# A change to a kernel

A Trainium2 kernel in raw Bass. Each change is traced through the code before it is run; then its result is given, and at the end why.

## The inputs

From the reference program:

~~~python
D_MODEL = 1024
BATCH = 1
SEQ = 256
DEPTH = 1
N_HEADS_DIL = 6
N_HEADS_MOBA = 6
N_HEADS_MEM = 4
N_HEADS_MIX = N_HEADS_DIL + N_HEADS_MOBA + N_HEADS_MEM
HEAD_DIM = D_MODEL // N_HEADS_MIX
W_DIL = N_HEADS_DIL * HEAD_DIM
W_MOBA = N_HEADS_MOBA * HEAD_DIM
W_MEM = N_HEADS_MEM * HEAD_DIM
MIX_WIDTH = W_DIL + W_MOBA + W_MEM
IN_WIDTH = 3 * W_DIL + 3 * W_MOBA + W_MEM
DIL_CONFIGS = ((128, 1), (512, 4), (2048, 16))
BAND_BLOCK = 128
MOBA_BLOCK = 256
MOBA_TOPK = 3
MOBA_QBLOCK = 128
MEM_LEN = 256
PEER_HEADS = 8
PEER_NKEYS = 128
PEER_EXPERTS = PEER_NKEYS * PEER_NKEYS
PEER_TOPK = 16
PEER_DKEY = 256
PEER_CHUNK = 128
RMS_EPS = 1e-6
NEG_INF = -1e30
DEPTH_2 = 2
CHUNK = 64
Q_BLOCK = 128
EPS = 1e-6
HEAD_DIM_2 = 64
FOX_HEADS = 8
FOX_W = FOX_HEADS * HEAD_DIM_2
SB_HEADS = 8
SB_W = SB_HEADS * HEAD_DIM_2
MLA_HEADS = 8
MLA_Q_RANK = 384
MLA_KV_RANK = 256
MLA_NOPE = 64
MLA_ROPE = 32
MLA_V = 64
MLA_W = MLA_HEADS * MLA_V
ROPE_BASE = 10000.0
N_BRANCH = 3
def setup_inputs(seed=0):
    out = dict(first_inputs(seed))
    for name, value in second_inputs(seed + 1).items():
        if name != "x":
            out[name + "_2"] = value
    return out
def setup_inputs(seed=0):
    import zlib
    import numpy as np
    out = dict(_drawn_inputs(seed))
    spreads = {}
    factors = {'qg_dil': 4.753,
     'kg_dil': 4.646,
     'qg_moba': 3.911,
     'kg_moba': 4.167,
     'qg_mem': 4.331,
     'kg_mem': 3.908,
     'g_memtok': 3.229,
     'og_dil': 3.725,
     'og_moba': 3.534,
     'og_mem': 4.26,
     'g_ffn': 2.944,
     'g_mix_2': 2.832,
     'b_ada_2': 5.403,
     'g_mla_q_2': 8.0,
     'w_mla_uq_2': 2.874,
     'g_mla_kv_2': 8.0}
    for name, (base, spread) in spreads.items():
        noise = np.random.default_rng([zlib.crc32(name.encode()), seed]).standard_normal(out[name].shape)
        drawn = base * np.exp(spread * noise) if base else spread * noise
        out[name] = jnp.asarray(drawn.astype(out[name].dtype))
    for name, factor in factors.items():
        out[name] = (out[name] * factor).astype(out[name].dtype)
    return out
~~~

## The kernel

This version passes the check below. Parts that the changes do not touch are left out, as marked.

~~~python
import math
from contextlib import ExitStack
import numpy as np
import concourse.bass as bass
from concourse import mybir
F32 = mybir.dt.float32
F32R = mybir.dt.float32r
U32 = mybir.dt.uint32
I32 = mybir.dt.int32
ALU = mybir.AluOpType
ACT = mybir.ActivationFunctionType
AX_X = mybir.AxisListType.X
P = 128
D = 1024
DC = D // P
S = 256
# ... lines 17 to 19 left out
SCALE = 1.0 / math.sqrt(HD)
MLA_SCALE = 96 ** -0.5
NLAYER = 2
FT = 22
NKEY = 128
LOWEST = -3.0e38
RING = 6
# ... lines 27 to 33 stand in the diff
S_V = S_MEM + MEM_K
S_MEM_V = S_V + W_IN_V // 2
S_VM = S_MEM_V + MEM_V
S_OUT1 = S_VM + W_IN_V // 2
# ... lines 38 to 44 stand in the diff
LAYER_ROWS = [r + j for r, n in ((R_QL, 3), (R_KVL, 2), (R_F, 1), (R_KR, 2), (R_FQK, 8), (R_FV, 4),
                                 (R_SQK, L_SLOTS - R_SQK)) for j in range(n)]
# ... lines 47 to 49 left out
assert S_LAYER % RING == 0 and L_SLOTS % RING == 0
# ... lines 51 to 53 left out
assert len(FIRST_ROWS) == S_OUT1
T_QK, T_MEM, T_V, T_MEM_V, T_VM, T_PQ, T_KEYS, T_LAYER = (
# ... lines 56 to 62 stand in the diff
    return 32 if h // 2 == L_F else 512
LT_QL, LT_KVL, LT_F, LT_KR, LT_FQK, LT_FV, LT_SQK, LT_SV, LT_UQ, LT_UK, LT_UV, LT_GATE, L_TILES = (
    int(x) for x in np.cumsum([0, 3, 2, 1, 2, 8, 2, 8, 2, 8, 4, 2, 24]))
assert L_TILES % 2 == 0
W_MIX, W_FFN, L_WIDE = 0, 1, 2
# ... lines 68 to 81 left out
C_ONES, C_BONES, C_IDENT, C_TRI, C_CAUS, C_CHNK, C_SB01, C_SBNEG, C_IOTA, C_IOTA16, C_INV, C_KEEP = (
# ... lines 83 to 131 left out
def build(nc, stream, consts, early, vecs, x_in, mem_in, keys_in, pos_in, cond_in, sel_in, ada_in, out):
    with ExitStack() as ctx:
        def sb(name, shape, dt=F32):
            return ctx.enter_context(nc.sbuf_tensor(name, shape, dt))
        def sem(name):
            return ctx.enter_context(nc.semaphore(name))
        ring = sb("ring", [P, RING, 1024])
        xT = sb("xT", [P, DC, S])
        uT_at = nc.sbuf_base
        uT = sb("uT", [P, DC, S])
        cst = sb("cst", [P, C_KEEP])
# ... lines 143 to 150 left out
        u_hi = nc.alloc_sbuf_tensor_at("u_hi", [P, DC, S], F32R, offset=sq_at)
        u_lo = nc.alloc_sbuf_tensor_at("u_lo", [P, DC, S], F32R, offset=uT_at)
        part_hi = sb("part_hi", [P, 4, 512], F32R)
        lo_at = nc.sbuf_base
        part_lo = sb("part_lo", [P, 4, 512], F32R)
# ... lines 156 to 178 left out
        cut = Cut()
# ... lines 180 to 185 left out
        bias = cut(12, 384)
# ... lines 187 to 191 left out
        oT = cut(8, S)
        ada_early = cut(8, D)
        cut = Cut()
        cut.at = AHEAD * S
        qry_at = cut.at
        qry = cut(16, S)
        keysT = cut(16, 128)
        query_end = cut.at
        cut.at = qry_at
# ... lines 201 to 204 left out
        cut.at = query_end
# ... lines 206 to 218 left out
        G = arena[:, :].rearrange("p (i t) -> p i t", i=NKEY)
# ... lines 220 to 224 left out
        cut = Cut()
        cut.at = shared_end
# ... lines 227 to 256 left out
        assert cut.at <= NKEY * S
# ... lines 258 to 262 left out
        f_hi = nc.alloc_sbuf_tensor_at("f_hi", [P, DC, FW], F32R, offset=arena_at + 4 * gates_at)
        f_lo = nc.alloc_sbuf_tensor_at("f_lo", [P, DC, FW], F32R, offset=arena_at + 4 * (gates_at + DC * FW))
# ... lines 265 to 271 stand in the diff
        EXP_AT, TURN_AT, LAST_LOWS = AHEAD - 9, AHEAD - 3, 6
        bank = [ctx.enter_context(nc.psum_tensor(f"bank{i}", [P, 512], F32)) for i in range(8)]
        ONES = cst[:, C_ONES:C_ONES + P]
        BONES = cst[:, C_BONES:C_BONES + P]
        IDENT = cst[:, C_IDENT:C_IDENT + P]
        TRI = cst[:, C_TRI:C_TRI + P]
        loaded = [sem(f"slot{i}_loaded") for i in range(RING)]
# ... lines 279 to 286 left out
        pos_loaded = sem("pos_loaded")
        keys_loaded = sem("keys_loaded")
# ... lines 289 to 305 left out
        p_normed = sem("mixed_normed_chunk_ready")
# ... lines 307 to 310 left out
        tile_full = sem("tile_full")
        tile_out = sem("tile_evicted")
# ... lines 313 to 333 left out
        pg_out = sem("pick_grid_evicted")
        ada_loaded = [sem(f"ada_late{i}_loaded") for i in range(6)]
# ... lines 336 to 342 stand in the diff
        rows_set = sem("forget_rows_of_ones_set")
        cum_moved = sem("forget_sums_moved")
# ... lines 345 to 351 left out
        turn_ready = sem("angles_ready")
# ... lines 353 to 395 left out
        def _(sp):
            for k in range(4):
                sp.dma_start(xT[:, 2 * k:2 * k + 2, :], x_in[:, 2 * k:2 * k + 2, :]).then_inc(x_loaded[k], 16)
            for s in range(2):
                sp.dma_start(ring[:, s, :], stream[s]).then_inc(loaded[s], 16)
            sp.dma_start(memT, mem_in).then_inc(mem_loaded, 16)
            for s in range(2, RING):
                sp.dma_start(ring[:, s, :], stream[s]).then_inc(loaded[s], 16)
            sp.dma_start(erl, early).then_inc(early_loaded, 16)
            sp.dma_start(cst[:, 512:C_KEEP], consts[:, 512:C_KEEP]).then_inc(cst_loaded, 16)
            sp.dma_start(cond[:, :], cond_in).then_inc(cond_loaded, 16)
            sp.dma_start(pos_i[:, :], pos_in).then_inc(pos_loaded, 16)
            nfirst = (S_PEER // RING) - 1
            for n in range(RING, 5 * RING):
                sp.wait_ge(slot_begun, n + 2 - RING)
                row = FIRST_ROWS[n] if n < S_OUT1 else n
                sp.dma_start(ring[:, n % RING, :], stream[row]).then_inc(loaded[n % RING], 16)
            with sp.Fori(5, 1 + nfirst) as it:
                for s in range(RING):
                    sp.wait_ge(slot_begun, it * RING + (s + 2 - RING))
                    sp.dma_start(ring[:, s, :], stream[it * RING + s]).then_inc(loaded[s], 16)
            sp.wait_ge(mix_taken, M_OUT1)
            sp.dma_start(keysT, keys_in).then_inc(keys_loaded, 16)
            def refill(it, s, row):
                sp.wait_ge(slot_begun, it * RING + (s + 2 - RING))
                sp.dma_start(ring[:, s, :], stream[row]).then_inc(loaded[s], 16)
# ... lines 422 to 445 left out
            with sp.Fori(0, NLAYER) as l:
                for n in range(L_SLOTS):
                    sp.wait_ge(slot_begun, l * L_SLOTS + (S_LAYER + n + 2 - RING))
                    sp.dma_start(ring[:, n % RING, :], stream[l * L_SLOTS + (S_LAYER + LAYER_ROWS[n])])\
                        .then_inc(loaded[n % RING], 16)
            for pair in range(4):
                sp.wait_ge(fin_ready, pair * 2 + 2)
                sp.dma_start(out[:, pair * 2:pair * 2 + 2, :], uT[:, pair * 2:pair * 2 + 2, :]).then_inc(stored, 16)
            sp.wait_ge(stored, 64)
        @block.tensor
        def _(pe):
            def slot(n, uses=0):
                pe.wait_ge(loaded[n % RING], (uses + (n // RING + 1)) * 16)
                return ring[:, n % RING, :]
            def free_bank(t, more=0):
                if not isinstance(more, int) or t >= 2:
                    pe.wait_ge(tile_out, more + (t - 1))
                return bank[t % 2]
            def linear(n, t, src, kc, uses=0, more=0, width=P, fresh=None):
                w = slot(n, uses)
                b = free_bank(t, more)
                for c in range(kc):
                    if fresh is not None:
                        pe.wait_ge(fresh[0], fresh[1] + (c + 1))
                    m = pe.matmul(b[0:width, 0:S], w[:, c * width:(c + 1) * width], src[:, c, :],
                                  start=c == 0, stop=c == kc - 1)
                    if c == 0:
                        m.then_inc(slot_begun, 1)
                m.then_inc(tile_full, 1)
                return m
# ... lines 476 to 548 left out
            def project_values(kind):
                n, t, src, per, width = pieces[kind]
# ... lines 551 to 553 left out
                if k == 0:
                    pe.wait_ge(tile_out, t)
# ... lines 556 to 562 left out
                if c == DC - 1:
                    m.then_inc(tile_full, 2)
# ... lines 565 to 570 left out
            for a in range(16 + 3):
# ... lines 572 to 585 left out
                if 0 <= a - 3:
                    if a - 3 in (0, 6, 10):
                        pe.wait_ge(tile_out, {0: T_V, 6: T_MEM_V, 10: T_VM}[a - 3] + 2)
# ... lines 589 to 606 left out
            pe.wait_ge(tile_out, T_PQ)
# ... lines 608 to 612 left out
            for j in range(4, 8):
                mix_part(j, PAIR_CHUNK, True, True)
                for c in {4: (), 5: (0, 1), 6: (2, 3), 7: (4, 5)}[j]:
# ... lines 616 to 633 stand in the diff
                    cc = (h % 2) * 4 + c
                    hi = part_hi[:, h % 4, c * width:(c + 1) * width]
                    lo = part_lo[:, h % 4, c * width:(c + 1) * width]
                    o, first, last = outs(cc)
                    if fresh is not None:
                        pe.wait_ge(fresh[0], fresh[1] + (cc + 1))
                    m = pe.matmul(o, hi, u(cc), start=first, stop=False, **flags)
                    if c == 0 and h % 2 == 0:
                        m.then_inc(slot_begun, 1)
                    m = pe.matmul(o, hi, l(cc), start=False, stop=False, **flags)
                    if c == 0:
                        m.then_inc(half_begun, 1)
                    m = pe.matmul(o, lo, u(cc), start=False, stop=last, **flags)
# ... lines 647 to 670 stand in the diff
                expert_act(i, i, 0)
            with pe.Fori(1, AHEAD // 6 - 1) as it:
# ... lines 673 to 714 left out
            for l in range(NLAYER):
                uses, tiles = l * (L_SLOTS // RING), l * L_TILES
                before, wide = l * L_HALVES + PEER_HALVES, l * (L_WIDE * DC)
# ... lines 718 to 722 left out
                def project(n, t, fresh=None, width=P):
# ... lines 724 to 727 left out
                    m.then_inc(tile_full, 1)
                def project_tokens(n, t):
                    pe.wait_ge(tile_out, tiles + (T_LAYER + t))
                    for c in range(DC):
                        h = 2 * n + c
                        pe.wait_ge(lo_ready, before + (h + 1))
                        hi, lo = part_hi[:, h % 4, :], part_lo[:, h % 4, :]
                        for tt in range(2):
# ... lines 736 to 740 left out
                            if tt == 0:
                                m.then_inc(half_begun, 1)
                            m = pe.matmul(o, u_hi[:, c, rows], lo, start=False, stop=c == DC - 1)
                    m.then_inc(tile_full, 2)
# ... lines 745 to 767 left out
                for j in range(8):
# ... lines 769 to 775 left out
                    m.then_inc(tile_full, 1)
                for j in range(4):
# ... lines 778 to 784 left out
                    m.then_inc(tile_full, 1)
# ... lines 786 to 789 left out
                def gate_logits(j):
# ... lines 791 to 794 left out
                    m.then_inc(tile_full, 1)
# ... lines 796 to 880 left out
                before = l * L_HALVES + (PEER_HALVES + LH_FFN)
# ... lines 882 to 888 left out
                def ffn_up(f, k, more, before, fresh=None):
                    if f >= 2:
                        pe.wait_ge(silu_done, more + (f - 1))
                    ffn_in(k, 2 * (f % 2), before, fresh).then_inc(g_full, 1)
                    if f >= 2:
                        pe.wait_ge(h_ready, more + (f - 1))
                    ffn_in(k + 1, 1 + 2 * (f % 2), before).then_inc(up_full, 1)
# ... lines 896 to 919 left out
        def _(act):
            def evict(t, dst, more=0, func=ACT.Copy, scale=1.0, bias=0.0, width=S, rows=P, cols=None):
                act.wait_ge(tile_full, more + (t + 1))
                src = bank[t % 2][0:rows, 0:width]
                return act.activation(dst, src, func, scale=scale, bias=bias).then_inc(tile_out, 1)
            def square(dst, src, scale=D ** -0.5):
                return act.activation(dst, src, ACT.Square, scale=scale)
            def root_of(dst, src, scale=1.0):
                return act.activation(dst, src, ACT.Sqrt, scale=scale, bias=small[:, 0:1])
            act.dma_start(cst[:, 0:512], consts[:, 0:512]).then_inc(ones_loaded, 16)
# ... lines 930 to 938 left out
            act.wait_ge(mem_loaded, 16)
            for c in range(DC):
# ... lines 941 to 949 stand in the diff
                if p >= 1:
                    act.wait_ge(pnorm_ready, p)
                act.activation(root[:, :], bank[6 + p % 2][:, :], ACT.Sqrt, scale=1.0 / HD,
                               bias=small[:, 0:1]).then_inc(proot_ready, 1)
# ... lines 954 to 965 left out
            def exps(a):
# ... lines 967 to 970 left out
                for qt in range(2):
                    lo, hi = (0, w) if qt == 0 else (w, w + 256)
                    m = act.activation(pr_sb[:, a % 3, lo:hi], sc_sb[:, a % 3, lo:hi], ACT.Exp,
                                       bias=small[:, 8 + 2 * (a % 3) + qt:9 + 2 * (a % 3) + qt],
                                       accum_out=small[:, 16 + 2 * (a % 3) + qt:17 + 2 * (a % 3) + qt])
                m.then_inc(exp_done, 1)
            def copy(a):
# ... lines 978 to 981 left out
                act.activation(pt_sb[:, a % 2, 0:w], bank[4][:, 0:w], ACT.Copy).then_inc(pt_copied, 1)
            def square_pair(p):
                act.wait_ge(out_taken, p + 1)
                square(sq[:, p, :], oT[:, PAIR_CHUNK[p], :], 1.0).then_inc(og_sq, 1)
            for a in range(16 + 2):
                if a in (3, 7, 13):
                    t, v, width = {3: (T_V, v_dil, 384), 7: (T_MEM_V, v_mem, 256), 13: (T_VM, v_moba, 384)}[a]
# ... lines 989 to 1007 left out
            root_of(wgt2[:, 0, :], bank[4][:, 0:S], 1.0 / 384).then_inc(og_root, 1)
# ... lines 1009 to 1019 stand in the diff
                    fetch_early(2)
            def gelu(i, more, dst=None):
                act.wait_ge(a_full, more + (i + 1))
                if i >= AHEAD + 2:
# ... lines 1024 to 1045 stand in the diff
                    act.wait_ge(pg_full, it * 4 + (q - 3))
                elif q:
                    act.wait_ge(a_full, AHEAD - 1 if q == 1 else AHEAD)
                for t in (2, 3):
                    act.activation(hot_j[q][:, t, :], cst[:, C_IOTA:C_IOTA + P], ACT.Abs,
                                   bias=pickT[:, 3, bass.ds(it * 16 + q * 4 + t, 1)])
            def last_columns(q):
                last = hot_j[q][:, 2:4, :].rearrange("p a b -> p (a b)")
                act.activation(last, last, ACT.Relu, scale=-1.0, bias=1.0).then_inc(col_last, 1)
            with act.Fori(0, AHEAD // 6 - 2) as it:
                for r in range(6):
                    high_parts(r + 2, it, 6)
                    gelu(r, it * 6, G[:, bass.ds(it * 6 + r, 1), :].rearrange("p a b -> p (a b)"))
            for i in range(AHEAD - 12, AHEAD):
# ... lines 1060 to 1065 left out
                if i == TURN_AT:
# ... lines 1067 to 1069 left out
                    act.activation(pickT[:, 2, :], bank[3][:, 0:S], ACT.Copy).then_inc(turn_out, 1)
# ... lines 1071 to 1081 left out
            def keep_grid(q, it):
                act.wait_ge(pg_scaled, it * 4 + (q + 1))
                act.activation(G[:, AHEAD:NKEY, bass.ds(it * 16 + q * 4, 4)],
                               bank[GRID_BANK[q]][:, :].rearrange("p (t i) -> p i t", t=4)[:, AHEAD:NKEY, :],
                               ACT.Copy).then_inc(pg_out, 1)
# ... lines 1087 to 1094 left out
            def fetch_ada(n, more):
                act.dma_start(ada_late[:, n % 6, :], ada_in[more + (ADA_EARLY + n)]).then_inc(ada_loaded[n % 6], 16)
# ... lines 1097 to 1104 left out
            k0 = 2 * AHEAD
# ... lines 1106 to 1111 left out
            turns = (NLAYER * ADA - ADA_EARLY) // 6
# ... lines 1113 to 1119 left out
            act.wait_ge(ada_used, (turns - 1) * 6 + 1)
# ... lines 1121 to 1134 left out
            def high_chunk(c, at, shift):
                act.wait_ge(u_chunk, at + (c + 1))
                act.activation(u_hi[:, c, :], uT[:, c, :], ACT.Identity, bias=shift).then_inc(uhi_chunk, 1)
            for l in range(NLAYER):
# ... lines 1139 to 1141 left out
                uses, wide = l * (L_SLOTS // RING), l * (L_WIDE * DC)
# ... lines 1143 to 1154 left out
                def ev_heads(t, dst, scale=1.0):
                    act.wait_ge(tile_full, tiles + (T_LAYER + t + 1))
                    for i in range(2):
                        m = act.activation(dst[i], bank[t % 2][i * HD:(i + 1) * HD, 0:S], ACT.Copy, scale=scale)
                    m.then_inc(tile_out, 1)
# ... lines 1160 to 1180 left out
                for k in range(1, L_UQ + 1):
# ... lines 1182 to 1194 left out
                    if k == L_FQK + 4:
# ... lines 1196 to 1199 left out
                        act.activation(fb[0:8, 3, :], fb[0:8, 2, :], ACT.Ln, bias=1.0).then_inc(f_ready, 1)
# ... lines 1201 to 1209 left out
                def unit_exps(u):
                    if UNITS[u][0] == BREAK:
# ... lines 1212 to 1216 left out
                        act.activation(e, e, ACT.Ln, bias=1.0).then_inc(ln_ready, 1)
# ... lines 1218 to 1221 left out
                    for qt, lo, hi in ((0, 0, P), (1, P, 384)):
                        k = 2 * (a % 3) + qt
                        m = act.activation(pr_sb[:, a % 3, lo:hi], sc_sb[:, a % 3, lo:hi], ACT.Exp,
                                           bias=small[:, 8 + k:9 + k], accum_out=small[:, 16 + k:17 + k])
                    m.then_inc(exp_done, 1)
                def unit_copy(u):
# ... lines 1228 to 1232 left out
                    act.activation(pt_sb[:, a % 2, 0:384], bank[4 + u % 2][:, 0:384], ACT.Copy).then_inc(pt_copied, 1)
# ... lines 1234 to 1260 left out
                def merged_high(c):
                    act.wait_ge(merged_ready, l * DC + (c + 1))
                    act.activation(m_hi[:, c, :], merged[:, c, :], ACT.Copy).then_inc(mhi_chunk, 1)
# ... lines 1264 to 1299 left out
                def silu(f, more):
                    act.wait_ge(gate_scaled, more + (f + 1))
                    g = act2[:, f % 2, :]
                    act.activation(g, g, ACT.Silu, bias=small[:, 57 + f % 2:58 + f % 2]).then_inc(silu_done, 1)
                before = l * L_HALVES + (PEER_HALVES + LH_FFN)
# ... lines 1305 to 1310 left out
                with act.Fori(0, (FT - 2) // 2) as it:
# ... lines 1312 to 1321 left out
        def _(pool):
            def low_half(n, h, before):
# ... lines 1324 to 1333 stand in the diff
                elif q:
                    pool.wait_ge(a_full, AHEAD - 1 if q == 1 else AHEAD)
                for t in (0, 1):
                    at = it * 16 + q * 4 + t
                    m = pool.tensor_scalar(hot_j[q][:, t, :], cst[:, C_IOTA:C_IOTA + P], pickT[:, 1, at:at + 1], None,
# ... lines 1339 to 1348 left out
        def _(v):
# ... lines 1350 to 1366 left out
            for p in range(9):
                if p < 8:
                    v.wait_ge(tile_out, T_QK + 2 * p + 2)
# ... lines 1370 to 1394 left out
            def modulation_early(n):
                if n < 8:
                    v.wait_ge(cond_ready, 1)
                v.wait_ge(ada_early_loaded[n % 8], 16 * (n // 8 + 1))
                w = ada_early[:, n % 8, :]
                v.tensor_tensor_reduce(w, w, cond[:, :], 1.0, 0.0, ALU.mult, ALU.add,
                                       mod[:, 0, n:n + 1]).then_inc(ada_early_used, 1)
            def top(a):
# ... lines 1403 to 1412 left out
                else:
                    for qt, lo, hi in ((0, 0, P), (1, P, 384)):
                        m = v.tensor_tensor_reduce(sc_sb[:, a % 3, lo:hi], b[:, lo:hi], bias[:, at, lo:hi],
                                                   1.0, LOWEST, ALU.add, ALU.max, mx[:, qt:qt + 1])
# ... lines 1417 to 1420 left out
            def normalise(a):
# ... lines 1422 to 1426 left out
                for qt in range(2):
                    lo, hi = (0, w) if qt == 0 else (w, w + 256)
# ... lines 1429 to 1434 stand in the diff
            for a in range(16 + 4):
                if a < 16:
                    top(a)
                if 0 <= a - 1 < 16:
                    normalise(a - 1)
                if a >= 5 and a % 2:
# ... lines 1441 to 1446 stand in the diff
                    normed(oT[:, c, :], oT[:, c, :], vec[:, V_OG + c:V_OG + c + 1], r, og_chunk)
            for g, (r, src, pairs) in enumerate(((rstd[:, 0:S], root[:, 0:S], (0, 1, 2)),
                                                 (rstd[:, S:2 * S], root[:, S:2 * S], (3, 4)),
                                                 (wgt2[:, 1, :], wgt2[:, 0, :], (5, 6, 7)))):
                v.wait_ge(og_root, g + 1)
# ... lines 1452 to 1501 stand in the diff
                v.drain()
# ... lines 1503 to 1514 left out
            for tt in range(2):
                v.wait_ge(tile_out, T_KEYS + 4 * (tt + 1))
# ... lines 1517 to 1519 left out
                v.wait_ge(tile_out, T_KEYS + 8)
# ... lines 1521 to 1559 left out
            def row_hots(q, it):
                if not isinstance(it, int):
# ... lines 1562 to 1564 left out
                for t in range(4):
                    m = v.tensor_scalar(hot_i[q][:, t, :], cst[:, C_IOTA:C_IOTA + P],
                                        pickT[:, 0, bass.ds(it * 16 + q * 4 + t, 1)],
                                        pickT[:, 2, bass.ds(it * 16 + q * 4 + t, 1)], ALU.is_equal, ALU.mult)
                m.then_inc(hot_ready, 1)
            def scale_grid(q, it):
                v.wait_ge(pg_full, it * 4 + (q + 1))
# ... lines 1572 to 1588 stand in the diff
            with v.Fori(1, S // 16) as it:
                for q in range(4):
                    scale_grid(q, it - 1)
                    row_hots(q, it)
# ... lines 1593 to 1603 stand in the diff
                v.tensor_tensor(w_lo[:, i % 2, :], src, w_hi[:, i % 2, :], ALU.subtract).then_inc(w_ready, 1)
            def weigh(i, more, gi):
                v.wait_ge(gelu_done, more + (i + 2))
                v.wait_ge(y_step, more + (i - 1))
                v.tensor_tensor(wgt2[:, i % 2, :], act2[:, i % 2, :], gi, ALU.mult)
                v.drain()
                split_weights(wgt2[:, i % 2, :], i)
            def weigh_ahead(i, it):
                if i >= 2 or not isinstance(it, int):
                    v.wait_ge(y_step, it * 12 + (i - 1))
                split_weights(G[:, bass.ds(it * 12 + i, 1), :].rearrange("p a b -> p (a b)"), i)
            def modulation(r, it):
                v.wait_ge(ada_loaded[r], it * 16 + 16)
                w = ada_late[:, r, :]
                v.tensor_tensor_reduce(w, w, cond[:, :], 1.0, 0.0, ALU.mult, ALU.add,
# ... lines 1619 to 1629 left out
            with v.Fori(1, AHEAD // 12) as it:
                sum_ahead(it)
            v.wait_ge(pg_out, S // 4)
            k0 = 2 * AHEAD
            low_parts(k0, 0)
            low_parts(k0 + 1, 0)
            weigh(AHEAD, 0, G[:, AHEAD, :])
            low_parts(k0 + 2, 0)
            low_parts(k0 + 3, 0)
            weigh(AHEAD + 1, 0, G[:, AHEAD + 1, :])
            turns = (NLAYER * ADA - ADA_EARLY) // 6
            with v.Fori(0, turns) as it:
                for r in range(6):
                    low_parts(k0 + 2 * r + 4, it)
                    modulation(r, it)
# ... lines 1645 to 1655 stand in the diff
                v.drain()
                for k, (col, gv) in enumerate(((8, VL_GMIX), (32, VL_GFFN))):
                    v.scalar_tensor_tensor(gmod[:, l, 8 * k:8 * k + 8], mod[:, l, col:col + 8], 1.0,
                                           vec[:, vl + gv:vl + gv + 8], ALU.add, ALU.mult)
            for c in range(DC):
                if c == 6:
                    v.wait_ge(y_step, NKEY)
                elif c % 2 == 0:
                    v.wait_ge(y_bank, c // 2 + 1)
                v.tensor_tensor(xT[:, c, :], bank[4 + c // 2][:, (c % 2) * S:(c % 2 + 1) * S], xT[:, c, :],
                                ALU.add).then_inc(x_chunk, 1)
            def normed_chunks(w, at, gain, shift):
# ... lines 1668 to 1670 left out
                for c in range(DC + 1):
# ... lines 1672 to 1674 left out
                    if c:
                        v.wait_ge(uhi_chunk, at + c)
                        v.scalar_tensor_tensor(u_lo[:, c - 1, :], uT[:, c - 1, :], shift(c - 1), u_hi[:, c - 1, :],
                                               ALU.add, ALU.subtract).then_inc(ulo_chunk, 1)
            for l in range(NLAYER):
# ... lines 1680 to 1692 left out
                before, wide = l * L_HALVES + PEER_HALVES, l * (L_WIDE * DC)
                def weight_low(h):
                    v.wait_ge(hi_ready, before + (h + 1))
                    w = half_width(h)
                    v.tensor_tensor(part_lo[:, h % 4, 0:w], ring[:, slot_of_half(h) % RING, (h % 2) * w:(h % 2 + 1) * w],
                                    part_hi[:, h % 4, 0:w], ALU.subtract).then_inc(lo_ready, 1)
# ... lines 1699 to 1702 left out
                for k in range(1, L_UQ):
# ... lines 1704 to 1706 left out
                    if k == L_F + 1:
                        v.wait_ge(tile_out, l * L_TILES + T_LAYER + LT_KVL + 2)
# ... lines 1709 to 1726 left out
                    if k == L_FQK + 3:
                        v.wait_ge(rope_ready, 1)
                        v.wait_ge(tile_out, l * L_TILES + T_LAYER + LT_KR + 2)
# ... lines 1730 to 1745 left out
                v.wait_ge(tile_out, l * L_TILES + T_LAYER + LT_UQ + 8)
# ... lines 1747 to 2061 left out
~~~

## The check

Each version is built for the chip and then run in the instruction-level simulator with its race detector on. The run must end, and the outputs must be finite and agree with the reference within bounds. A version can fail by a data race, a semaphore race, a deadlock, NaN or inf, wrong values, a read of memory that it has not written, or a refusal by the build. The simulator fills memory that was never written with NaN and refuses most reads of bytes that still belong to an earlier tile.

## Change 1, to the kernel above

~~~diff
--- before.py
+++ after.py
@@ -27,7 +27,7 @@
 W_IN_QK, W_IN_V, MEM_K, MEM_V, W_OUT1, PEER_Q = 14, 8, 2, 2, 8, 16
 ADA = 48
 PEER_SLOTS = 2 * NKEY
-ADA_EARLY = 24
+ADA_EARLY = 18
 AHEAD = 48
 S_QK = 0
 S_MEM = S_QK + W_IN_QK
@@ -38,7 +38,9 @@
 S_PQ = S_OUT1 + W_OUT1
 S_PEER = S_PQ + PEER_Q
 S_LAYER = S_PEER + PEER_SLOTS
-PEER_HALVES = 2 * PEER_SLOTS
+PQ_PLAIN = 2
+PQ_HALVES = 2 * (PEER_Q - PQ_PLAIN)
+PEER_HALVES = PQ_HALVES + 2 * PEER_SLOTS
 L_QL, L_KVL, L_F, L_KR, L_FQK, L_FV, L_SQK, L_SV, L_UQ, L_UK, L_UV, L_GATE, L_WO, L_OUT, L_FFN, L_SLOTS = (
     int(x) for x in np.cumsum([0, 3, 2, 1, 2, 8, 4, 8, 4, 4, 2, 2, 24, 12, 8, 3 * FT]))
 R_F, R_FQK, R_FV, R_KR, R_QL, R_KVL, R_SQK = (int(x) for x in np.cumsum([0, 1, 8, 4, 2, 3, 2]))
@@ -56,7 +58,7 @@
     int(x) for x in np.cumsum([0, W_IN_QK, 2, 2, 2, 2, PEER_Q, 8]))
 LH_IN, LH_GATE, LH_WO, LH_OUT, LH_FFN, L_HALVES = (
     int(x) for x in np.cumsum([0, 2 * L_UQ, 48, 24, 16, 6 * FT]))
-assert all(h % 4 == 0 for h in (PEER_HALVES, LH_GATE, LH_WO, LH_OUT, LH_FFN, L_HALVES))
+assert all(h % 4 == 0 for h in (PQ_HALVES, PEER_HALVES, LH_GATE, LH_WO, LH_OUT, LH_FFN, L_HALVES))
 def slot_of_half(h):
     return h // 2 if h < LH_GATE else L_GATE + (h - LH_GATE) // 2
 def half_width(h):
@@ -265,7 +267,7 @@
         assert 2 * DC * FW <= 24 * S
         sq_latent = sc_sb[:, 0:2, :].rearrange("p a b -> p (a b)").rearrange("p (a b) -> p a b", b=S)
         sq_kv = sc_sb[:, 2:3, :].rearrange("p a b -> p (a b)").rearrange("p (a b) -> p a b", b=S)
-        tab = oT[:, 0:5, :]
+        tab = bias[:, :, :].rearrange("p a b -> p (a b)")[:, 0:5 * S].rearrange("p (a b) -> p a b", a=5)
         sp_sb = arena[:, fb_at:fb_at + 3 * 384].rearrange("p (a b) -> p a b", a=3)
         pos_i = sb("pos_i", [P, S], I32)
         GRID_BANK = (2, 3, 0, 1)
@@ -336,7 +338,8 @@
         half_begun = sem("half_slot_begun")
         hi_ready = sem("high_parts_ready")
         lo_ready = sem("low_parts_ready")
-        usplit_ready = sem("normed_parts_ready")
+        phi_chunk = sem("mixed_normed_high_chunk_ready")
+        plo_chunk = sem("mixed_normed_low_chunk_ready")
         ada_used = sem("ada_used")
         ada_early_loaded = [sem(f"ada_early{i}_loaded") for i in range(8)]
         ada_early_used = sem("ada_early_used")
@@ -616,18 +619,6 @@
                     mixed_sum(c)
             mixed_sum(6)
             mixed_sum(7)
-            for j in range(PEER_Q):
-                linear(S_PQ + j, T_PQ + j, uT, DC, fresh=(p_normed, 0) if j == 0 else None)
-            pe.wait_ge(keys_loaded, 16)
-            pe.wait_ge(tile_out, T_KEYS)
-            for j in range(8):
-                tt, g0 = j // 4, (j % 4) * 4
-                b = free_bank(T_KEYS + j)
-                for g in range(4):
-                    side, h = (g0 + g) // 8, (g0 + g) % 8
-                    m = pe.matmul(b[:, g * P:(g + 1) * P], qry[:, 2 * h + side, tt * P:(tt + 1) * P],
-                                  keysT[:, g0 + g, :], start=True, stop=True)
-                m.then_inc(tile_full, 1)
             def passes(h, before, outs, u, l, fresh=None, width=P, bank_done=None, **flags):
                 pe.wait_ge(lo_ready, before + (h + 1))
                 for c in range(4):
@@ -647,24 +638,43 @@
                     if bank_done is not None and cc in (1, 3, 5):
                         m.then_inc(bank_done, 1)
                 return m
+            for j in range(PEER_Q):
+                if j < PQ_PLAIN:
+                    linear(S_PQ + j, T_PQ + j, uT, DC, fresh=(p_normed, 0) if j == 0 else None)
+                    continue
+                b = free_bank(T_PQ + j)
+                for h in (2 * (j - PQ_PLAIN), 2 * (j - PQ_PLAIN) + 1):
+                    m = passes(h, 0, lambda c: (b[:, 0:S], c == 0, c == DC - 1),
+                               lambda c: u_hi[:, c, :], lambda c: u_lo[:, c, :],
+                               (plo_chunk, 0) if j == PQ_PLAIN else None)
+                m.then_inc(tile_full, 1)
+            pe.wait_ge(keys_loaded, 16)
+            pe.wait_ge(tile_out, T_KEYS)
+            for j in range(8):
+                tt, g0 = j // 4, (j % 4) * 4
+                b = free_bank(T_KEYS + j)
+                for g in range(4):
+                    side, h = (g0 + g) // 8, (g0 + g) % 8
+                    m = pe.matmul(b[:, g * P:(g + 1) * P], qry[:, 2 * h + side, tt * P:(tt + 1) * P],
+                                  keysT[:, g0 + g, :], start=True, stop=True)
+                m.then_inc(tile_full, 1)
             def expert_act(i, k, turns, slots=12):
                 more = turns * 6
                 if not isinstance(more, int) or i >= 2:
                     pe.wait_ge(gelu_done, more + i)
                 for h in (2 * k, 2 * k + 1):
-                    m = passes(h, turns * (2 * slots), lambda c: (bank[i % 2][:, 0:S], c == 0, c == DC - 1),
+                    m = passes(h, turns * (2 * slots) + PQ_HALVES, lambda c: (bank[i % 2][:, 0:S], c == 0, c == DC - 1),
                                lambda c: u_hi[:, c, :], lambda c: u_lo[:, c, :])
                 m.then_inc(a_full, 1)
             def expert_sum(i, k, turns, experts=6, slots=12):
                 first = i == 0 and isinstance(turns, int)
                 pe.wait_ge(w_ready, turns * experts + (i + 1))
                 for h in (2 * k, 2 * k + 1):
-                    m = passes(h, turns * (2 * slots), lambda c: (bank[4 + c // 2][:, (c % 2) * S:(c % 2 + 1) * S],
+                    m = passes(h, turns * (2 * slots) + PQ_HALVES, lambda c: (bank[4 + c // 2][:, (c % 2) * S:(c % 2 + 1) * S],
                                                                     first and c % 2 == 0, False),
                                lambda c: w_hi[:, i % 2, :], lambda c: w_lo[:, i % 2, :],
                                bank_done=y_bank if i == NKEY - 1 else None, skip_group_check=True)
                 m.then_inc(y_step, 1)
-            pe.wait_ge(usplit_ready, 1)
             for i in range(6):
                 if i < 2:
                     pe.wait_ge(tile_out, T_LAYER - 1 + i)
@@ -941,9 +951,10 @@
                 m = square(sq[:, c, :], memT[:, c, :])
             m.then_inc(mem_sq, 1)
             def fetch_early(b):
+                n = min(8, ADA_EARLY - 8 * b)
                 if b:
-                    act.wait_ge(ada_early_used, 8 * b)
-                for k in range(8):
+                    act.wait_ge(ada_early_used, 8 * (b - 1) + n)
+                for k in range(n):
                     act.dma_start(ada_early[:, k, :], ada_in[8 * b + k]).then_inc(ada_early_loaded[k], 16)
             def pair_root(p):
                 act.wait_ge(psum_ready, p + 1)
@@ -1009,11 +1020,35 @@
             for c in range(DC):
                 act.wait_ge(mix_taken, c + 1)
                 square(sq[:, c, :], xT[:, c, :]).then_inc(p_sq, 1)
+            def split_half(n, h, uses, before, width=512):
+                act.wait_ge(loaded[n % RING], (uses + (n // RING + 1)) * 16)
+                if not isinstance(before, int) or before + h >= 4:
+                    act.wait_ge(half_begun, before + (h - 2))
+                act.activation(part_hi[:, h % 4, 0:width], ring[:, n % RING, (h % 2) * width:(h % 2 + 1) * width],
+                               ACT.Copy).then_inc(hi_ready, 1)
+            def split_slot(n, k, uses, before):
+                for h in (2 * k, 2 * k + 1):
+                    split_half(n, h, uses, before)
+            def high_parts(k, turns, slots=12):
+                split_slot(S_PEER + k, k, turns * (slots // RING), turns * (2 * slots) + PQ_HALVES)
+            def query_high(h):
+                split_half(S_PQ + PQ_PLAIN + h // 2, h, 0, 0)
             act.wait_ge(p_sum, 1)
             root_of(root[:, 0:S], bank[0][:, 0:S]).then_inc(p_root, 1)
+            query_high(0)
+            query_high(1)
+            for c in range(DC):
+                act.wait_ge(p_normed, c + 1)
+                act.activation(u_hi[:, c, :], uT[:, c, :], ACT.Copy).then_inc(phi_chunk, 1)
+            query_high(2)
+            query_high(3)
             for j in range(PEER_Q):
+                if 2 <= j < PEER_Q - 2:
+                    query_high(2 * j)
                 evict(T_PQ + j, qry[:, j, :])
-                if j == 8:
+                if 2 <= j < PEER_Q - 2:
+                    query_high(2 * j + 1)
+                if j == 6:
                     act.wait_ge(turn_ready, 1)
                     act.activation(cosT[:, :], tab[:, 0, :], ACT.Sin)
                     act.activation(sinT[:, :], tab[:, 1, :], ACT.Sin).then_inc(rope_ready, 1)
@@ -1024,22 +1059,12 @@
                     act.wait_ge(w_ready, more + (i - 1))
                 act.activation(act2[:, i % 2, :] if dst is None else dst, bank[i % 2][:, 0:S], ACT.Gelu)\
                     .then_inc(gelu_done, 1)
-            def split_half(n, h, uses, before, width=512):
-                act.wait_ge(loaded[n % RING], (uses + (n // RING + 1)) * 16)
-                if not isinstance(before, int) or before + h >= 4:
-                    act.wait_ge(half_begun, before + (h - 2))
-                act.activation(part_hi[:, h % 4, 0:width], ring[:, n % RING, (h % 2) * width:(h % 2 + 1) * width],
-                               ACT.Copy).then_inc(hi_ready, 1)
-            def split_slot(n, k, uses, before):
-                for h in (2 * k, 2 * k + 1):
-                    split_half(n, h, uses, before)
-            def high_parts(k, turns, slots=12):
-                split_slot(S_PEER + k, k, turns * (slots // RING), turns * (2 * slots))
             high_parts(0, 0)
-            high_parts(1, 0)
+            split_half(S_PEER + 1, 2, 0, PQ_HALVES)
             for j in range(8):
                 evict(T_KEYS + j, simi[:, j // 4, (j % 4) * 4:(j % 4) * 4 + 4, :].rearrange("p a b -> p (a b)"),
                       width=512)
+            split_half(S_PEER + 1, 3, 0, PQ_HALVES)
             act.drain().then_inc(gelu_done, 1)
             def column_distance(q, it):
                 if not isinstance(it, int):
@@ -1324,10 +1349,11 @@
                 pool.wait_ge(hi_ready, before + (h + 1))
                 pool.tensor_tensor(part_lo[:, h % 4, :], ring[:, n % RING, (h % 2) * 512:(h % 2 + 1) * 512],
                                    part_hi[:, h % 4, :], ALU.subtract).then_inc(lo_ready, 1)
+            pool.wait_ge(lo_ready, PQ_HALVES)
             with pool.Fori(0, (AHEAD - LAST_LOWS) // 6) as it:
                 for r in range(6):
                     for h in (2 * r, 2 * r + 1):
-                        low_half(S_PEER + r, h, it * 12)
+                        low_half(S_PEER + r, h, it * 12 + PQ_HALVES)
             def column_hots(q, it):
                 if it:
                     pool.wait_ge(pg_full, it * 4 + (q - 3))
@@ -1429,6 +1455,13 @@
                     pr = pr_sb[:, a % 3, lo:hi]
                     m = v.tensor_scalar(pr, pr, r[:, qt:qt + 1], None, ALU.mult)
                 m.then_inc(prob_ready, 1)
+            def rest_of_half(n, h, before):
+                v.wait_ge(hi_ready, before + (h + 1))
+                v.tensor_tensor(part_lo[:, h % 4, :], ring[:, n % RING, (h % 2) * 512:(h % 2 + 1) * 512],
+                                part_hi[:, h % 4, :], ALU.subtract).then_inc(lo_ready, 1)
+            def rest_of_slot(n, k, before):
+                for h in (2 * k, 2 * k + 1):
+                    rest_of_half(n, h, before)
             def take(p):
                 v.wait_ge(pv_full, 2 * p + 2)
                 v.tensor_copy(oT[:, PAIR_CHUNK[p], :], bank[6 + p % 2][:, 0:S]).then_inc(out_taken, 1)
@@ -1441,6 +1474,13 @@
                     take((a - 5) // 2)
                 if 2 <= a < 10:
                     modulation_early(a - 2)
+            v.wait_ge(pos_loaded, 16)
+            ang, kf, t1 = tab[:, 2, :], tab[:, 3, :], tab[:, 4, :]
+            v.tensor_copy(t1, pos_i[:, :])
+            v.drain()
+            v.tensor_scalar(ang, t1, cst[:, C_INV:C_INV + 1], None, ALU.mult)
+            v.drain()
+            MAGIC = 12582912.0
             def group_normed(r, pairs):
                 for p in pairs:
                     c = PAIR_CHUNK[p]
@@ -1452,50 +1492,53 @@
                 v.reciprocal(r, src)
                 v.drain()
                 group_normed(r, pairs)
+            def turn_table(k):
+                r = tab[:, k, :]
+                v.tensor_scalar(kf, ang, 1.0 / (2 * math.pi), 0.25 if k == 0 else 0.0, ALU.mult, ALU.add)
+                v.drain()
+                v.tensor_scalar(kf, kf, MAGIC, None, ALU.add)
+                v.drain()
+                v.tensor_scalar(kf, kf, MAGIC, None, ALU.subtract)
+                v.drain()
+                v.scalar_tensor_tensor(r, kf, -6.28125, ang, ALU.mult, ALU.add)
+                v.drain()
+                v.scalar_tensor_tensor(r, kf, -0.0019340515136718750, r, ALU.mult, ALU.add)
+                v.drain()
+                v.scalar_tensor_tensor(r, kf, -(2 * math.pi - 6.28125 - 0.0019340515136718750), r, ALU.mult, ALU.add)
+                v.drain()
+                if k == 0:
+                    v.tensor_scalar(r, r, math.pi / 2, None, ALU.add)
+                    v.drain()
+                v.tensor_scalar(r, r, 3.1415925, -3.1415925, ALU.min, ALU.max)
+                v.drain()
+                if k == 1:
+                    v.tensor_scalar(r, r, cst[:, C_INV + 1:C_INV + 2], None, ALU.mult)
             for j in range(M_OUT1):
                 v.wait_ge(mix_full, j + 1)
                 v.tensor_tensor(xT[:, j, :], bank[j][:, 0:S], xT[:, j, :], ALU.add).then_inc(mix_taken, 1)
+                if j in (3, 4):
+                    turn_table(j - 3)
+                if j == 4:
+                    v.drain().then_inc(turn_ready, 1)
+                if j in (5, 6):
+                    modulation_early(2 * j - 2)
+                    modulation_early(2 * j - 1)
             v.wait_ge(p_root, 1)
             v.reciprocal(rstd[:, 0:S], root[:, 0:S])
             v.drain()
             for c in range(DC):
                 normed(uT[:, c, :], xT[:, c, :], vec[:, V_GFFN + c:V_GFFN + c + 1], rstd[:, 0:S], p_normed)
+            v.wait_ge(tile_full, T_PQ + PQ_PLAIN)
+            for c in range(DC):
+                v.wait_ge(phi_chunk, c + 1)
+                v.tensor_tensor(u_lo[:, c, :], uT[:, c, :], u_hi[:, c, :], ALU.subtract).then_inc(plo_chunk, 1)
+            for h in range(PQ_HALVES):
+                rest_of_half(S_PQ + PQ_PLAIN + h // 2, h, 0)
+                if h % 4 == 3 and h < 16:
+                    modulation_early(12 + h // 4)
+                if h >= 24 and h % 2:
+                    modulation_early(4 + h // 2)
             v.drain()
-            v.tensor_copy(u_hi[:, :, :], uT[:, :, :])
-            v.wait_ge(pos_loaded, 16)
-            ang, kf, t1 = tab[:, 2, :], tab[:, 3, :], tab[:, 4, :]
-            v.tensor_copy(t1, pos_i[:, :])
-            v.drain()
-            v.tensor_scalar(ang, t1, cst[:, C_INV:C_INV + 1], None, ALU.mult)
-            v.drain()
-            MAGIC = 12582912.0
-            for k in range(2):
-                r = tab[:, k, :]
-                v.tensor_scalar(kf, ang, 1.0 / (2 * math.pi), 0.25 if k == 0 else 0.0, ALU.mult, ALU.add)
-                v.drain()
-                v.tensor_scalar(kf, kf, MAGIC, None, ALU.add)
-                v.drain()
-                v.tensor_scalar(kf, kf, MAGIC, None, ALU.subtract)
-                v.drain()
-                v.scalar_tensor_tensor(r, kf, -6.28125, ang, ALU.mult, ALU.add)
-                v.drain()
-                v.scalar_tensor_tensor(r, kf, -0.0019340515136718750, r, ALU.mult, ALU.add)
-                v.drain()
-                v.scalar_tensor_tensor(r, kf, -(2 * math.pi - 6.28125 - 0.0019340515136718750), r, ALU.mult, ALU.add)
-                v.drain()
-                if k == 0:
-                    v.tensor_scalar(r, r, math.pi / 2, None, ALU.add)
-                    v.drain()
-                v.tensor_scalar(r, r, 3.1415925, -3.1415925, ALU.min, ALU.max)
-                v.drain()
-                if k == 1:
-                    v.tensor_scalar(r, r, cst[:, C_INV + 1:C_INV + 2], None, ALU.mult)
-            v.drain().then_inc(turn_ready, 1)
-            for n in range(8, 24):
-                modulation_early(n)
-            v.drain()
-            v.wait_ge(tile_full, T_KEYS)
-            v.tensor_tensor(u_lo[:, :, :], uT[:, :, :], u_hi[:, :, :], ALU.subtract).then_inc(usplit_ready, 1)
             def top16(groups, width, src, rest, val, idx):
                 for g in groups:
                     v.max(val(g)[:, 0:8], src(g))
@@ -1572,17 +1615,12 @@
                 part = G[:, 0:AHEAD, bass.ds(it * 16 + q * 4, 4)]
                 v.tensor_tensor(part, bank[GRID_BANK[q]][:, :].rearrange("p (t i) -> p i t", t=4)[:, 0:AHEAD, :], part,
                                 ALU.mult).then_inc(pg_scaled, 1)
-            def rest_of_slot(n, k, before):
-                for h in (2 * k, 2 * k + 1):
-                    v.wait_ge(hi_ready, before + (h + 1))
-                    v.tensor_tensor(part_lo[:, h % 4, :], ring[:, n % RING, (h % 2) * 512:(h % 2 + 1) * 512],
-                                    part_hi[:, h % 4, :], ALU.subtract).then_inc(lo_ready, 1)
-            v.wait_ge(lo_ready, 2 * (AHEAD - LAST_LOWS))
+            v.wait_ge(lo_ready, PQ_HALVES + 2 * (AHEAD - LAST_LOWS))
             for k in range(AHEAD - LAST_LOWS, AHEAD - 1):
-                rest_of_slot(S_PEER + k, k, 0)
+                rest_of_slot(S_PEER + k, k, PQ_HALVES)
             v.wait_ge(turn_out, 1)
             row_hots(0, 0)
-            rest_of_slot(S_PEER + AHEAD - 1, AHEAD - 1, 0)
+            rest_of_slot(S_PEER + AHEAD - 1, AHEAD - 1, PQ_HALVES)
             for q in range(1, 4):
                 row_hots(q, 0)
             v.wait_ge(gelu_done, AHEAD + 1)
@@ -1593,11 +1631,11 @@
             for q in range(4):
                 scale_grid(q, S // 16 - 1)
                 if q == 1:
-                    rest_of_slot(S_PEER + AHEAD, AHEAD, 0)
+                    rest_of_slot(S_PEER + AHEAD, AHEAD, PQ_HALVES)
             v.drain().then_inc(ada_used, 1)
             v.wait_ge(cond_ready, 1)
             def low_parts(k, turns):
-                rest_of_slot(S_PEER + k, k, turns * 24)
+                rest_of_slot(S_PEER + k, k, turns * 24 + PQ_HALVES)
             def split_weights(src, i):
                 v.tensor_copy(w_hi[:, i % 2, :], src)
                 v.drain()
@@ -1645,11 +1683,6 @@
                     low_parts(k0 + 2 * r + 5, it)
                     weigh(AHEAD + r + 2, it * 6, G[:, bass.ds(it * 6 + AHEAD + r + 2, 1), :].rearrange("p a b -> p (a b)"))
                 keep_modulation(it * 6 + ADA_EARLY)
-            with v.Fori(turns, (NKEY - AHEAD - 2) // 6) as it:
-                for r in range(6):
-                    low_parts(k0 + 2 * r + 4, it)
-                    low_parts(k0 + 2 * r + 5, it)
-                    weigh(AHEAD + r + 2, it * 6, G[:, bass.ds(it * 6 + AHEAD + r + 2, 1), :].rearrange("p a b -> p (a b)"))
             for l in range(NLAYER):
                 vl = V_LAYER + l * VL_COLS
                 v.tensor_tensor(mod[:, l, :], mod[:, l, :], vec[:, vl + VL_BADA:vl + VL_BADA + ADA], ALU.add)
~~~

### Trace

1. Hunks in order.
 - `ADA_EARLY` 24 to 18.
 - `PQ_HALVES = 28` joins `PEER_HALVES`, and an assert is widened.
 - `tab` moves from `oT` to the first 1280 columns of `bias`.
 - `usplit_ready` becomes `phi_chunk` and `plo_chunk`.
 - PE: query tiles 2..15 use `passes` on `part_hi`/`part_lo`, and expert half counts shift by 28.
 - ACT: `fetch_early` is resized, `split_half` moves up, `query_high` and the `u_hi` chunk copies appear, the Sin goes from j 8 to j 6, and the second peer slot is split around the key evictions.
 - Pool waits `lo_ready` 28.
 - V: angle work moves earlier, modulations are respread, `u_lo` goes by chunk, 28 low halves are added, and the tail `Fori(turns, 13)` goes.

2. Constants. S_PQ = 34, S_PEER = 50, S_LAYER = 306. T_PQ = 22 and T_KEYS = 38. PQ_HALVES = 2·14 = 28 and PEER_HALVES = 28 + 512 = 540, both multiples of 4, so the `h % 4` slots keep their phase. turns = (96 − 18)/6 = 13, and the removed loop's range would be 13..13, which is empty.

3. Are early modulations complete and correctly fetched? `fetch_early` gives n = 8, 8, 2. For b = 2 the wait is 8·1 + 2 = 10, so items 8 and 9 have left slots 0 and 1. V runs 0..7 in the attention loop; 8, 9 at j = 5; 10, 11 at j = 6; 12..15 at h = 3, 7, 11, 15; 16, 17 at h = 25, 27. That totals 18. Item 16 waits for `ada_early_loaded[0]` at 48, from the fetch under ACT's j == 6, which needs a count of 10 that V reached earlier. Late items start at `ada_in[more + 18]`, and `keep_modulation(it * 6 + 18)` covers 18..95, with 48 on a six boundary. The body of `keep_modulation` and ACT's late fetch loop are left out.

4. `tab` in `bias`. The only printed reader of `bias` is V's `top(a)`, issued before the copy into t1 on the same engine, with V's drains between. The view `(a b)` then `[0:1280]` then `a=5` is legal. `ang` is followed by a drain before use; each step of `turn_table` is followed by a drain; `turn_ready` is raised by a drain after k = 1. ACT reads the table at j == 6, after evicting query tiles 0..5 into `qry`, arena columns 12288..16384. Could `bias` lie there? The offsets before it are left out. Nothing printed places it there, so this stays a residual doubt. The move itself is needed: `oT` is still read by `group_normed` and the mix when the angles are now formed.

5. `u_hi` lies on `sq`. ACT writes it after `p_sum`, so PE's sums have finished reading the squares, and after `p_normed` c+1. `u_lo` lies on `uT`. V first does `v.wait_ge(tile_full, T_PQ + PQ_PLAIN)`, a count of 24, so both plain tiles have finished reading `uT`; `phi_chunk` c+1 covers ACT's read. PE takes `plo_chunk` cc+1 through `fresh` in both halves of tile 2 before touching `u_hi` or `u_lo`; the later tiles follow on PE, whose matmuls the Trainium skill's TensorE page states start and complete in program order. This closes the in-place overwrite.

6. Half-ring, first trips. `query_high(0..3)` have `before + h < 4`, so no PE wait. The highest slot is 37, whose refill needs `slot_begun` 33; all mix slots through 33 have begun when `p_sum` is up. At j = 2, `query_high(4)` waits `half_begun` 2: halves 0 and 1, both of tile 2, whose bank wait is `tile_out` 23, met by evicting tile 0. `query_high(5)`, after evict j = 2, waits 3: half 2 in tile 3, needing `tile_out` 24, met.

7. Middle and last. At j = 8, h = 16 waits 14: half 13 in tile 8, low parts 0..13, high parts already issued through 15. h = 17 waits 15: half 14 in tile 9, bank free after eviction 7. At j = 13, h = 26 waits 24, then 27 waits 25, the same pattern; the loop ends with exactly 28. `half_begun >= h − 2` means half h−3 began, so half h−4 is finished and its `part_hi`/`part_lo` place is free. V writes the low place only after `hi_ready`, which carries that wait.

8. Ring reuse. Slots are now read by ACT and V rather than PE. Slot n is refilled at `slot_begun >= n − 4`, so slot n−5 has begun, and its even half waited `lo_ready` past both halves of slot n−6. Both readers are therefore finished. `passes` increments `slot_begun` once per slot, like `linear`.

9. Handover to experts. `high_parts(0, 0)` waits `half_begun` 26 and 27, and S_PEER+1 half 2 waits 28: all query halves, reachable since every query eviction is already issued. Half 3 waits 29, the first expert half. PE reaches it after the keys with `tile_out >= T_LAYER − 1`, and the eight key evictions stand before that split. It also needs `lo_ready` 29, from Pool, which waits for 28 and then `hi_ready` 29. Had half 3 stayed before the evictions, a cycle would exist; its new place breaks it.

10. `lo_ready` has two producers: V to 28, Pool after 28 for 7·12 = 84, then V after `PQ_HALVES + 2·42` = 112. They never increment in the same interval. All printed users of expert halves add 28: `expert_act`, `expert_sum`, `high_parts`, the two `split_half(S_PEER + 1, ...)` calls, `low_half`, `rest_of_slot` calls, `low_parts`. Layers use PEER_HALVES.

11. Banks and operands. Tile 22 is on bank 0: its first matmul waits `p_normed`, behind `p_root`, so ACT has read bank 0. Query tiles alternate 0 and 1 behind `free_bank`. Each accumulates with start only at c = 0 of the hi·u product and stop at the last lo·u, one group per bank, the single-group rule of the Trainium skill's PSUM page. Pool touches SBUF only. hi+lo keeps the query close to the plain product, dropping lo·lo; two tiles stay plain.

12. Removed `tile_full >= T_KEYS` on V: it guarded `uT` against plain reads, now only two tiles, covered in step 5. V's later key work waits `tile_out` T_KEYS + 4, which is stronger for the queries.

13. The riskiest new access is the overwrite of `uT` by `u_lo` while query tiles are in flight, closed by the wait for `tile_full` 24 and `plo_chunk`. Left-out residues are the offset of `bias` and ACT's late loop at 13 turns. No printed line yields a fault; the forecast is a pass.

Verdict before the run: it passes the check (chance of passing: 77 in 100).

### Result

The version passed the check.

## Why change 1 passed

A near version deadlocked:

~~~text
DeadlockException: Deadlock detected!
simulate(): machine quiescent with 62 timeline(s) still parked — deadlock:
  core 0 I-10437: parked on SemWait { wait: SyncWait { sync_type: semaphore, id: 171, ant_name: Some("half_slot_begun"), wait_mode: sem_ge_imm, wait_value: Some(29), wait_reg: None }, receive_overhead_ns: 8 }
  core 0 I-13456: parked on SemWait { wait: SyncWait { sync_type: semaphore, id: 172, ant_name: Some("high_parts_ready"), wait_mode: sem_ge_reg, wait_value: None, wait_reg: Some("Pool_tmp_13453") }, receive_overhead_ns: 35 }
[cut]
~~~

From that version to this one:

~~~diff
--- before.py
+++ after.py
@@ -1061,8 +1061,9 @@
                     .then_inc(gelu_done, 1)
             high_parts(0, 0)
-            high_parts(1, 0)
+            split_half(S_PEER + 1, 2, 0, PQ_HALVES)
             for j in range(8):
                 evict(T_KEYS + j, simi[:, j // 4, (j % 4) * 4:(j % 4) * 4 + 4, :].rearrange("p a b -> p (a b)"),
                       width=512)
+            split_half(S_PEER + 1, 3, 0, PQ_HALVES)
             act.drain().then_inc(gelu_done, 1)
             def column_distance(q, it):
~~~

The easiest place to break is the handover from query halves to expert halves. Half 3 of the experts has `before + h` = 28 + 3, so `split_half` waits for `half_begun` 28 + 1 = 29, an increment that only the first expert half on PE gives. Before that half PE must finish eight key tiles, and `free_bank` makes key tile `j` wait for `tile_out` 37 + j. Key tile 2 therefore needs 39, the first key eviction on ACT.

This version issues only half 2 (wait 28, met by the last query half) before the evictions, and puts `split_half(S_PEER + 1, 3, 0, PQ_HALVES)` after them. The near version ran `high_parts(1, 0)` first. ACT then stood at half 3 with all key evictions behind it.

The message shows exactly a `half_slot_begun` wait for 29, likely that ACT instruction. Pool parked on `high_parts_ready` is likely stalled behind ACT and not part of the cycle, waiting for 32 with 31 given; the message prints no value for it. The code decides this: ACT must not wait for a later PE step while PE needs an eviction queued behind that wait. What the two versions do on a chip: not run.

The trace in hindsight. The forecast was right. Step 9 decided it: it derived the wait of 29 and foresaw the cycle that the near run shows, `half_slot_begun` 29 included. Step 13 ranks the overwrite of `uT` as riskiest; that place is also closed, by `v.wait_ge(tile_full, T_PQ + PQ_PLAIN)`, 24.

Step 4 is false at "after evicting query tiles 0..5": `evict(T_PQ + j, ...)` precedes `if j == 6`, so tiles 0..6 are evicted. Its question then covers one tile more.

The offset of `bias` (step 4) and the late fetch loop with 13 turns (steps 3 and 13) rested on left-out lines. The pass settles both for the simulator, with no fault reported.

To carry over. When a split into halves continues a running count, so that an early use that once skipped its wait now waits, check whether the count it waits for depends on evictions queued later on the same engine.
